# A change to a kernel

A Trainium2 kernel in raw Bass. Each change is traced through the code before it is run; then its result is given, and at the end why.

## The inputs

From the reference program:

~~~python
D_MODEL = 1024
BATCH = 1
SEQ = 256
DEPTH = 2
HEAD_DIM = 64
N_Q_HEADS = 8
N_KV_HEADS = 2
GQA_GROUP = N_Q_HEADS // N_KV_HEADS
ATTN_WIDTH = N_Q_HEADS * HEAD_DIM
KV_WIDTH = N_KV_HEADS * HEAD_DIM
QKV_COLS = ATTN_WIDTH + 2 * KV_WIDTH
CONV_WIDTH = D_MODEL - ATTN_WIDTH
IN_COLS = QKV_COLS + 3 * CONV_WIDTH
D_FF = 2752
BLOCK = 128
WINDOW = 128
N_BUCKETS = 32
MAX_DISTANCE = 128
GRID_W = 64
ROPE_THETA = 10000.0
SHORT_K = 3
HYENA_EMB = 33
HYENA_FILTER_WIDTH = 64
HYENA_MIN_DECAY = math.log(1e-2) / 0.3
HYENA_MAX_DECAY = math.log(1e-2) / 1.5
EPS = 1e-6
NEG_INF = -1e30
N_EVEN = (DEPTH + 1) // 2
N_ODD = DEPTH // 2
N_HEADS = D_MODEL // HEAD_DIM
A_HEADS = N_HEADS // 2
A_BRANCHES = ((128, 1), (512, 4), (2048, 16))
B_HEADS = N_HEADS - A_HEADS
B_Q_RANK = D_MODEL // 4
IDX_HEADS = 8
IDX_DIM = 32
TOPK_MAX = 256
C_HEADS = N_HEADS
C_KV_HEADS = C_HEADS // 8
C_WINDOW = 128
D_FF_2 = 2816
NUM_BUCKETS = 32
MAX_DISTANCE_2 = 2048
N_EVEN_2 = (DEPTH + 1) // 2
def setup_inputs(seed=0):
    out = dict(first_inputs(seed))
    for name, value in second_inputs(seed + 1).items():
        if name != "x":
            out[name + "_2"] = value
    return out
def setup_inputs(seed=0):
    import zlib
    import numpy as np
    out = dict(_drawn_inputs(seed))
    spreads = {}
    factors = {'rel_table': 2.869,
     'a_qk_g': 8.0,
     'a_sink': 8.0,
     'b_conv_b': 5.644,
     'c_qk_g': 8.0,
     'd_conv_b': 3.372,
     'd_f_b1': 3.349,
     'd_f_b2': 3.477,
     'd_f_b3': 3.146,
     'd_f_freq': 4.665,
     'final_g_2': 2.867,
     'hyb_cq_g_2': 4.24,
     'swa_sinks_2': 4.274}
    for name, (base, spread) in spreads.items():
        noise = np.random.default_rng([zlib.crc32(name.encode()), seed]).standard_normal(out[name].shape)
        drawn = base * np.exp(spread * noise) if base else spread * noise
        out[name] = __import__('jax').numpy.asarray(drawn.astype(out[name].dtype))
    for name, factor in factors.items():
        out[name] = (out[name] * factor).astype(out[name].dtype)
    return out
~~~

## The kernel

This version passes the check below. Parts that the changes do not touch are left out, as marked.

~~~python
import math
from contextlib import ExitStack
import numpy as np
import concourse.bass as bass
from concourse import mybir
F32 = mybir.dt.float32
BF16 = mybir.dt.bfloat16
F32R = mybir.dt.float32r
ALU = mybir.AluOpType
ACT = mybir.ActivationFunctionType
AX = mybir.AxisListType
P = 128
D = 1024
KD = D // P
S = 256
# ... lines 16 to 25 left out
NPAIR = 3
NDOWN = 3
MODR = 4
AHEAD = 2
LAG = 2
NMOD = 18
# ... lines 32 to 45 left out
def offsets(widths):
    at, out = 0, {}
    for name, w in widths.items():
# ... lines 49 to 51 left out
PAR_AT, PAR_W = offsets(PAR)
CST_AT, CST_W = offsets(CST)
CST0_AT, CST0_W = offsets(CST0)
STAGES = [("ffn", 66), ("ab", 26), ("ffn", 66), ("ffn", 66), ("cd", 26), ("ffn", 66),
          ("ffn", 66), ("hy", 33), ("ffn", 66), ("ffn", 66), ("sw", 18), ("ffn", 66)]
FIRST = []
_n = 0
for _kind, _blocks in STAGES:
    FIRST.append(_n)
    _n += -(-_blocks // 3)
NT = _n
def half(t):
    return any(kind == "ffn" and i < 6 and t == FIRST[i] + HALF for i, (kind, _) in enumerate(STAGES))
def split_groups():
    entry, steps, own, leave = [], {}, {}, {}
    for i, (kind, blocks) in enumerate(STAGES):
        f, after = FIRST[i], FIRST[i] + -(-blocks // 3)
        entry.append([(f, 2)] if kind != "ffn" else [(f + 1, 0), (f + 1, 1)] if i and STAGES[i - 1][0] != "ffn" else [])
        if kind == "ffn":
            for j in range(NFF):
                steps[i, j] = [(f + j + 2, b) for b in range(1 if half(f + j + 2) else 2)] + [(f + j, 2)]
            if i == 0:
                steps[0, 0] = []
        else:
            own[i] = [(f + 1, 2)] + [(t, b) for t in range(f + 2, after) for b in range(3) if 3 * (t - f) + b < blocks]
            leave[i] = [(after, 0), (after, 1)]
    return entry, steps, own, leave
ENTRY, STEPS, OWN, LEAVE = split_groups()
def smooth(i, j):
    return j >= (UNSHIFTED if i == 0 else 2 if i in RAW else 1 if i >= 6 else 0)
BEGIN = [(0, 0), (0, 1), (1, 0), (1, 1), (2, 0), (2, 1), (0, 2)]
SPLITS = list(BEGIN)
for _i, (_kind, _blocks) in enumerate(STAGES):
    SPLITS += ENTRY[_i]
    if _kind == "ffn":
        for _j in range(NFF):
            SPLITS += STEPS[_i, _j]
    else:
        SPLITS += OWN[_i] + LEAVE[_i]
SPLITS = [(t, b) for t, b in SPLITS if t < NT]
SPLIT_NO = {s: n + 1 for n, s in enumerate(SPLITS)}
assert len(SPLIT_NO) == len(SPLITS)
DOWN_NO = {t: n for n, t in enumerate(sorted(t for t, b in SPLITS if b == 2))}
DOWN_TRIPLES = sorted(DOWN_NO)
def spread(first, last, slots, less=0):
    blocks = [(g, k) for g in range(first, last) for k in range(KD)][:(last - first) * KD - less]
    cut = [len(blocks) * s // slots for s in range(slots + 1)]
    return [blocks[cut[s]:cut[s + 1]] for s in range(slots)]
# ... lines 100 to 135 stand in the diff
    return groups
LOADS = load_groups()
LAYER_AT, TAP_AT = (3, 6, 9), (12, 13, 14, 15)
MIXERS = {
    "ab": dict(chunks=18, values={5}),
    "cd": dict(chunks=18, values={5}),
    "hy": dict(chunks=23, values={8, 9, 10, 11, 18, 19, 20, 21}),
    "sw": dict(chunks=10, values={9}),
}
PAIRS = {
    "hy": [(c, 4 + c, 8 + c, (2 * c, 2 * c + 1), None, c) for c in range(4)]
          + [(c, 14 + c, 18 + c, (8 + 2 * c, 9 + 2 * c), None, 4 + c) for c in range(4)],
    "cd": [(c, 4, 5, None, None, c) for c in range(4)],
    "ab": [(18 + c, 4, 5, (c, c + 4), (c, c + 4), c) for c in range(4)],
    "sw": [(c, 8, 9, (c, c + 8), (8 + c, 16 + c), c) for c in range(8)],
}
CHUNKS = {
    "ab": [0, 1, 2, 3, 4, 5] + [c + g for g in range(4) for c in (10, 14, 6)],
    "cd": [0, 1, 2, 3, 4, 5, 10, 14, 11, 15, 12, 16, 13, 17, 6, 7, 8, 9],
    "sw": [8, 9] + list(range(8)),
}
PART = {"ab": {4: [4, 5], 5: [0]}, "hy": {7: [0], 8: [1], 9: [2], 10: [3]}, "sw": {4: [0], 5: [1], 6: [2], 7: [3], 8: [4], 9: [5]}}
EARLY = {"ab": [0, 1, 4, 5], "hy": [0, 1, 2, 3], "sw": [0, 1, 2, 3]}
CD_PLAIN = 6
AUX, WQB = 24, 23
CHUNKS["hy"] = [12, 13, 22, 0, 4, 8, 1, AUX, WQB, 5, 9, 2, 6, 10, 3, 7, 11, 14, 18, 15, 19, 16, 20, 17, 21]
HY_VALUES = [n for n, c in enumerate(CHUNKS["hy"]) if c in MIXERS["hy"]["values"]]
HY_OTHERS = [n for n, c in enumerate(CHUNKS["hy"]) if c < AUX - 1 and c not in MIXERS["hy"]["values"]]
HY_BANKED = [6] + list(range(9, 25))
def build(nc, stream, wmod, par, cst, cst0, xT, crow, out):
    scratch = nc.dram_tensor("bias_rows", (4, 16, 512), F32)
    with ExitStack() as ctx:
        def sb(name, shape, dt=F32):
            return ctx.enter_context(nc.sbuf_tensor(name, shape, dt))
        def sem(name):
            return ctx.enter_context(nc.semaphore(name))
        base = -(-nc.sbuf_base // 32) * 32
        room = [base]
        def take(size):
            at, room[0] = room[0], room[0] + -(-size // 32) * 32
            return at
        def at(name, offset, shape, dt=F32):
            return nc.alloc_sbuf_tensor_at(name, shape, dt, offset=offset)
        low_p_at, hi_p_at = take(NPAIR * 8192), take(NPAIR * 8192)
        low_d_at, hi_d_at = take(NDOWN * 4096), take(NDOWN * 4096)
# ... lines 181 to 186 left out
        land_p = at("land_p", low_p_at, [P, NPAIR, 2, D])
        low_p = at("low_p", low_p_at, [P, NPAIR, 2, D], F32R)
        hi_p = at("hi_p", hi_p_at, [P, NPAIR, 2, D], F32R)
        land_d = at("land_d", low_d_at, [P, NDOWN, D])
        low_d = at("low_d", low_d_at, [P, NDOWN, D], F32R)
        hi_d = at("hi_d", hi_d_at, [P, NDOWN, D], F32R)
# ... lines 193 to 200 left out
        modw = at("modw", modw_at, [P, MODR, D])
# ... lines 202 to 239 left out
        def hi_block(t, b):
            return hi_p[:, t % NPAIR, b, :] if b < 2 else hi_d[:, DOWN_NO[t] % NDOWN, :]
        def low_block(t, b):
            return low_p[:, t % NPAIR, b, :] if b < 2 else low_d[:, DOWN_NO[t] % NDOWN, :]
        def land_block(t, b):
            return land_p[:, t % NPAIR, b, :] if b < 2 else land_d[:, DOWN_NO[t] % NDOWN, :]
        def mod_slot(g, k):
            if g < 2 and k >= MODR:
                return biasT[:].rearrange("p h c -> p (h c)")[:, 2048 + (k - MODR) * D:2048 + (k - MODR + 1) * D]
            if (6, 4) <= (g, k) < (8, 0):
                return biasT[:].rearrange("p h c -> p (h c)")[:, 4096 + k % 2 * D:4096 + (k % 2 + 1) * D]
            return modw[:, k % MODR, :]
# ... lines 252 to 280 left out
        f_sq = f_taps.rearrange("p d t c -> p (d t) c")
        f_sum, f_dif = KI[:], KR[:]
        f_all = qb[:, 2:4, :].rearrange("p k s -> p (k s)")
        sig, act_in = gu[:, :, 0, :], gu[:, :, 1, :]
        norm_c = gu[:, 0].rearrange("p a s -> p (a s)")
        ucv = wide[:, 0:3072].rearrange("p (c s) -> p c s", s=S)
        ztok = wide[:, 3072:4096].rearrange("p (t c) -> p t c", t=TT)
        YR = wide[:, 4096:5120].rearrange("p (t c) -> p t c", t=TT)
        YN = wide[:, 5120:6144].rearrange("p (t c) -> p t c", t=TT)
        sqh = sq
        def fh(l):
            return spare[0:64, 2048 + l * S:2048 + (l + 1) * S]
        def ft(i):
            return spare[0:64, 4864 + i * S:4864 + (i + 1) * S]
        acc = ctx.enter_context(nc.psum_tensor("acc", [P, 4 * 512], F32))
        pwv = ctx.enter_context(nc.psum_tensor("pw", [P, (LAG + 1) * 512], F32))
        pw = [pwv[:, i * 512:(i + 1) * 512] for i in range(LAG + 1)]
        pssq = ctx.enter_context(nc.psum_tensor("pssq", [P, 512], F32))
        def sink_col(i):
            o = PAR_AT["sinkA"][0]
            return par_s[:, o + i:o + i + 1]
        def pa(name, i=0, w=1, rows=P):
            o, _ = PAR_AT[name]
            return par_s[0:rows, o + i:o + i + w]
        def cs(name, i=0, w=None, rows=P):
            o, full = CST_AT[name]
            return cst_s[0:rows, o + i:o + i + (full if w is None else w)]
        def c0(name, i=0, w=None, rows=P):
            o, full = CST0_AT[name]
            return late_s[0:rows, o - HOT + i:o - HOT + i + (full if w is None else w)]
        msk = cs("causal").rearrange("p (t s) -> p t s", t=TT)
        relu = cs("C", 0, 2048).rearrange("p (r b s) -> p r b s", r=2, b=4)
        accv = acc[:].rearrange("p (k s) -> p k s", s=S)
        def raw_bank(i, j):
            first = 2 if STAGES[i - 1][0] == "ab" else 0
            at = pwv[:, 0:1024] if j else acc[:, first * 512:first * 512 + 1024]
            return at.rearrange("p (b c) -> p b c", b=2)
        inv_bank = (acc[:, 1536:1536 + S], pw[0][:, 0:S], pw[1][:, 0:S], pw[2][:, 0:S])
        land_load = [sem(f"land_load{i}") for i in range(NPAIR)]
        down_load = [sem(f"down_load{i}") for i in range(NDOWN)]
        gains_set = sem("gains_set")
        hi_ready, lo_ready = sem("hi_ready"), sem("lo_ready")
        triple_used = sem("triple_used")
        mod_load = [sem(f"mod_load{i}") for i in range(2 * MODR)]
        mod_used = sem("mod_used")
        cond_in = sem("cond_in")
        taps_out = sem("taps_out")
        sums_set = sem("sums_set")
        spectrum_ready = sem("spectrum_ready")
        decay_in = sem("decay_in")
        mod_done = sem("mod_done")
        par_in, rest_in, cst_in, cst0_in, x_in = sem("par_in"), sem("rest_in"), sem("cst_in"), sem("cst0_in"), sem("x_in")
        ones_set = sem("ones_set")
        tab_step, sums_joined, fg_scaled = sem("tab_step"), sem("sums_joined"), sem("fg_scaled")
        cond_done = sem("cond_done")
        filt_mm, filt_dve, filt_act = sem("filt_mm"), sem("filt_dve"), sem("filt_act")
        rows_ready, rows_saved, bias_in = sem("rows_ready"), sem("rows_saved"), sem("bias_in")
        scaled, sum_ready, rsT_mm, rsT_ready = sem("scaled"), sem("sum_ready"), sem("rsT_mm"), sem("rsT_ready")
        sq_ready, ssq_ready = sem("sq_ready"), sem("ssq_ready")
        affine_ready, h_hi_ready, h_ready = sem("affine_ready"), sem("h_hi_ready"), sem("h_ready")
        gu_ready, silu_done, gated_ready = sem("gu_ready"), sem("silu_done"), sem("gated_ready")
        a_hi_ready, act_ready = sem("a_hi_ready"), sem("act_ready")
        x_updated, acc_done = sem("x_updated"), sem("acc_done")
        proj_mm, proj_evac = sem("proj_mm"), sem("proj_evac")
        mix_mm, mix_dve = sem("mix_mm"), sem("mix_dve")
        qk_ready, mask_ready = sem("qk_ready"), sem("mask_ready")
        dve_step = sem("dve_step")
        pair_s, pair_b, pair_e, pair_n = sem("pair_s"), sem("pair_b"), sem("pair_e"), sem("pair_n")
        pair_t, pair_c, pair_v = sem("pair_t"), sem("pair_c"), sem("pair_v")
        pair_oh, pair_o, conv_done = sem("pair_oh"), sem("pair_o"), sem("conv_done")
        conv_base, conv_evac, z_ready = sem("conv_base"), sem("conv_evac"), sem("z_ready")
        zt_mm, zt_copied, spec_mm, y_ready, inv_mm = sem("zt_mm"), sem("zt_copied"), sem("spec_mm"), sem("y_ready"), sem("inv_mm")
        rotg_set = sem("rotg_set")
        val_evac, qb_ready, no_sink_set = sem("val_evac"), sem("qb_ready"), sem("no_sink_set")
        cq_sq, cq_mm, cq_ready, idx_mm = sem("cq_sq"), sem("cq_mm"), sem("cq_ready"), sem("idx_mm")
        qidx_ready, wqb_mm, relu_done, relu_used, idx_scores = sem("qidx_ready"), sem("wqb_mm"), sem("relu_done"), sem("relu_used"), sem("idx_scores")
        root_ready, ln_done = sem("root_ready"), sem("ln_done")
        raw_hi_ready, raw_ready, shift_ready = sem("raw_hi_ready"), sem("raw_ready"), sem("shift_ready")
        bias_out, raw_scaled = sem("bias_out"), sem("raw_scaled")
        plain_hi_ready, plain_ready, shift0_ready = sem("plain_hi_ready"), sem("plain_ready"), sem("shift0_ready")
        bias0_mm, bias0_out = sem("bias0_mm"), sem("bias0_out")
        out_saved = sem("out_saved")
        ffn_no, proj_no = {}, {}
        nf = np_ = 0
        for i, (kind, _) in enumerate(STAGES):
            if kind == "ffn":
                ffn_no[i] = nf
# ... lines 368 to 372 left out
        for i, (kind, _) in enumerate(STAGES):
            if kind in PAIRS:
                pair_no[i] = n_pairs
                n_pairs += len(PAIRS[kind])
        NSTAGE = len(STAGES)
        kinds = [kind for kind, _ in STAGES]
        evac_no = {i: n - (12 if i > kinds.index("cd") else 0) - (8 if i > kinds.index("hy") else 0) for i, n in proj_no.items()}
        STAGE_OF = {kind: i for i, (kind, _) in enumerate(STAGES)}
        AFTER = [FIRST[i] + -(-blocks // 3) for i, (_, blocks) in enumerate(STAGES)]
        ROOT = {}
        for i, (kind, _) in enumerate(STAGES):
            ROOT["norm", i] = len(ROOT) + 1
            if kind == "cd":
                ROOT["filter"] = len(ROOT) + 1
            if kind in ("ab", "cd", "hy"):
                ROOT[kind] = len(ROOT) + 1
        ROOT["norm", NSTAGE] = len(ROOT) + 1
        def deferred(n):
            return 6 <= n < NSTAGE
        SUM_NO = {n: m + 1 for m, n in enumerate([n for n in range(NSTAGE) if n in RAW or n == 4 or 6 <= n])}
        JOINED = (1, NSTAGE)
        def hy_bank(n):
            if n < 6:
                return (pw[0][:], pw[1][:], acc[:, 0:512], acc[:, 512:1024], acc[:, 1024:1536], acc[:, 1536:2048])[n]
            return (pw[0][:], pw[1][:])[HY_BANKED.index(n) % 2]
        def pair_bank(kind, g):
            return 1024 if kind == "cd" else 1024 + g % 2 * 512
        def seen(kind, tt):
            return P if kind in ("hy", "sw") and tt == 0 else S
        def unit_rows(t):
            return P // 2 if half(t) else P
        def pair_buffer(kind, p, g):
            return pb_deep[p % 3] if kind in DEEP else (pb_cd if kind == "cd" else pb)[g % 2]
        DEEP = ("hy", "sw")
        HY_SPLITS = {p: OWN[STAGE_OF["hy"]][a + 1:b + 1] for p, a, b in ((0, 12, 13), (1, 13, 14), (2, 14, 16), (3, 16, 18), (4, 18, 20),
                                                                         (5, 20, 22), (6, 22, 24), (7, 24, 25), (8, 25, 26), (9, 26, 27))}
        SW_SPLITS = {p: OWN[STAGE_OF["sw"]][a + 1:b + 1] for p, a, b in ((0, 3, 5), (1, 5, 6), (2, 6, 7), (3, 7, 8), (4, 8, 9),
                                                                         (5, 9, 10), (7, 10, 11), (8, 11, 12))}
        block = ctx.enter_context(nc.Block())
        @block.sync
# ... lines 413 to 425 stand in the diff
                    if t - NPAIR < UNSHIFTED:
                        sp.wait_ge(bias0_mm, 1 if t == NPAIR else 2)
                    elif kinds[old] == "ffn":
                        sp.wait_ge(gu_ready, ffn_no[old] * NFF + t - NPAIR - FIRST[old] + 1)
                    else:
                        sp.wait_ge(triple_used, t - NPAIR + 1)
                w = D if half(t) else 2 * D
                sp.dma_start(land_p[:, t % NPAIR].rearrange("p b n -> p (b n)")[:, 0:w], stream[t, :, 0:w]).then_inc(land_load[t % NPAIR], 16)
            def load_down(t):
                n = DOWN_NO[t]
                if n >= NDOWN:
                    sp.wait_ge(triple_used, DOWN_TRIPLES[n - NDOWN] + 1)
                sp.dma_start(land_d[:, n % NDOWN], stream[t, :, 2 * D:3 * D]).then_inc(down_load[n % NDOWN], 16)
            load_pair(0)
            for k in range(2):
                load_mod(0, k)
            sp.dma_start(x[:], xT).then_inc(x_in, 16)
            sp.dma_start(par_s[:, 0:PAR_FIRST], par[:, 0:PAR_FIRST]).then_inc(par_in, 16)
            for k in range(2, KD):
                load_mod(0, k)
            load_pair(1)
            for k in range(4):
                load_mod(1, k)
            load_pair(2)
            load_down(0)
            for k in range(4, KD):
                load_mod(1, k)
# ... lines 453 to 461 stand in the diff
                    if i == 0 and n == 10:
                        sp.dma_start(par_s[:, PAR_FIRST:PAR_W], par[:, PAR_FIRST:PAR_W]).then_inc(rest_in, 16)
                        sp.dma_start(oh_s[0:99, :], cst0[0:99, 0:HOT // 2]).then_inc(cst0_in, 16)
                    if i == 0 and n == 15:
                        sp.dma_start(cst_s[:], cst).then_inc(cst_in, 16)
                    if i == 2 and n == 0:
                        sp.wait_ge(ssq_ready, 3)
                        sp.dma_start(late_s, cst0[:, HOT:CST0_W]).then_inc(decay_in, 16)
            for k, n in ((0, 2), (2, 2), (4, 2), (6, 1), (7, 1)):
                sp.wait_ge(affine_ready, KD * 6 + k + n)
                sp.dma_start(out[:, k:k + n, :], h[:, k:k + n, :]).then_inc(out_saved, 16)
            sp.wait_ge(out_saved, 80)
        @block.gpsimd
        def _(pool):
            g = nc.gpsimd
            g.memset(eps_col[:], EPS)
            g.memset(no_sink[:], 3e38).then_inc(no_sink_set, 1)
            g.memset(ones[:], 1.0).then_inc(ones_set, 1)
# ... lines 480 to 488 stand in the diff
            g.tensor_scalar(par_s[:, o2:o2 + 48], par_s[:, o2:o2 + 48], TWICE, None, ALU.mult).then_inc(gains_set, 1)
            tab = par_s[:, PAR_AT["tab1"][0]:PAR_AT["tab1"][0] + 24]
            table_step(1, g.tensor_copy(tab_b[:], tab))
            table_step(2, g.tensor_tensor(tab_r[:], tab, tab_b[:], ALU.subtract))
            table_step(3, g.tensor_copy(tab_b[32:64], tab_r[32:64]))
# ... lines 494 to 499 stand in the diff
            pool.wait_ge(rows_saved, 64)
            for sets, before in (([(0, 0, 8)], None), ([(1, 0, 8), (2, 8, 8)], "cd"), ([(3, 0, 16)], "hy")):
                if before == "cd":
                    pool.wait_ge(conv_done, 8)
                elif before == "hy":
                    pool.wait_ge(pair_b, pair_no[STAGE_OF["hy"]] + 8)
                for which, at, count in sets:
# ... lines 507 to 512 stand in the diff
            mm = nc.tensor.matmul
            def await_triple(t, blocks=3):
                pe.wait_ge(lo_ready, SPLIT_NO[t, blocks - 1])
            def product(o, lhs, rhs, start, stop):
                mm(o, lhs[0], rhs[0], start=start, stop=False, skip_group_check=True)
                return mm(o, lhs[1], rhs[1], start=False, stop=stop, skip_group_check=True)
            def weights(t, b, i, j, n=P):
                return [r(t, b)[:, i * n + j.start:i * n + j.stop] for r in (hi_block, low_block)]
            def hidden(k, j=slice(0, S)):
                return [h_hi[:, k, j], h_lo[:, k, j]]
            def filter_start():
                pe.wait_ge(tab_step, 6)
                pe.wait_ge(cst0_in, 16)
                for i, (o, n) in enumerate(((0, 8), (8, 8), (16, 8), (8, 16))):
                    mm(acc[0:n, i * 512:(i + 1) * 512], tab_b[0:99, o:o + n], oh_b[0:99, i * 512:(i + 1) * 512],
                       start=True, stop=True).then_inc(filt_mm, 1)
            def filter_layer(l):
                if l:
                    pe.wait_ge(filt_act, l)
                else:
                    pe.wait_ge(decay_in, 16)
                    pe.wait_ge(root_ready, ROOT["norm", 2])
                mm(pssq[0:64, 0:S], pa(("fw1", "fw2", "fw3")[l], 0, 64, 64 if l else 33), fh(l - 1) if l else c0("zT", rows=33),
                   start=True, stop=True).then_inc(filt_mm, 1)
            def filter_tap(n):
                pe.wait_ge(filt_act, 3)
                if n:
                    pe.wait_ge(taps_out, n)
                mm(pssq[:], fh(2)[:, (n % 2) * P:(n % 2 + 1) * P], pa("fw4", (n // 2) * 512, 512, 64),
                   start=True, stop=True).then_inc(filt_mm, 1)
            def filter_spectrum():
                pe.wait_ge(sums_set, 2)
                mm(pw[2][:], ones[:], f_all, start=True, stop=True).then_inc(filt_mm, 1)
                spectrum(f_sum, f_dif).then_inc(filt_mm, 1)
            def keep_busy(bank, count):
                for _ in range(count):
                    mm(bank[:, 0:P], ones[:], ones[:], start=True, stop=True)
            def spectrum(a, b):
                for c, src in enumerate((a, b)):
                    if c:
# ... lines 553 to 575 left out
            def ffn(i):
                f0, t0 = ffn_no[i] * NFF, FIRST[i]
# ... lines 578 to 634 left out
                def down(j, k):
# ... lines 636 to 645 left out
                    if k == KD - 1:
                        m.then_inc(triple_used, 1)
                    return m
                for j in range(NFF):
# ... lines 650 to 660 left out
                    elif j < 2 and i in RAW:
                        pe.wait_ge(act_ready, f0)
                        up_raw(j)
                    elif i and j == (2 if i in RAW else 0):
# ... lines 665 to 669 left out
                    for k in range(KD if j >= LAG else 0):
                        down(j - LAG, k)
                for b in range(4):
                    for j in range(NFF - LAG, NFF):
                        for k in (2 * b, 2 * b + 1):
                            m = down(j, k)
# ... lines 676 to 690 left out
            def chunk(i, kind, n):
                t, b = FIRST[i] + n // 3, n % 3
# ... lines 693 to 705 left out
                if CHUNKS[kind][n] in MIXERS[kind]["values"]:
                    for tt in range(TT):
                        for k in range(KD):
                            m = product(bank[:, tt * P:(tt + 1) * P], hidden(k, slice(tt * P, (tt + 1) * P)),
                                        weights(t, b, k, slice(0, P)), start=(tt == 0 and k == 0), stop=(k == KD - 1))
                            if n and b == tt == k == 0:
                                m.then_inc(triple_used, 1)
                else:
                    for k in range(KD):
# ... lines 715 to 718 left out
                        if n and b == k == 0:
                            m.then_inc(triple_used, 1)
                m.then_inc(proj_mm, 1)
            def pair_scores(i, kind, p):
                qc, kc, vc, bias, _, oc = PAIRS[kind][p]
# ... lines 724 to 726 left out
                elif g:
# ... lines 728 to 763 left out
            def pair_values(i, kind, p):
                qc, kc, vc, bias, _, oc = PAIRS[kind][p]
# ... lines 766 to 769 left out
                elif g >= 2:
# ... lines 771 to 783 left out
            def out_products(i, j, ks, first=0, last=KD - 1):
                n = STAGES[i][1] - KD + j
                t, b = FIRST[i] + n // 3, n % 3
                await_triple(t, b + 1)
                for k in ks:
                    m = product(out_bank(j), weights(t, b, k, slice(0, P)), [o_hi[:, k, :], o_lo[:, k, :]],
                                start=(k == first and j % 2 == 0), stop=(k == last))
                    if first == 4 and k == 4 and j == 0:
                        m.then_inc(triple_used, 1)
                return m
            def out_part(i, kind, p):
                for k in PART[kind].get(p, []):
# ... lines 796 to 801 left out
            def merge_rest(i, kind):
                g = pair_no[i] + len(PAIRS[kind])
                seen_ks = [k for ks in PART[kind].values() for k in ks]
                last = PAIRS[kind][-1][-1]
                low = [k for k in range(KD) if k not in seen_ks and k != last] + [last]
                high = [k for k in range(KD) if k not in EARLY[kind] and k != last] + [last]
# ... lines 808 to 814 left out
                out_products(i, 0, low, -1, last)
                m = out_products(i, 1, low, -1, last)
                if not ab:
                    m.then_inc(triple_used, 1)
                out_products(i, 2, low[0:1], -1, last).then_inc(acc_done, 1)
                m = out_products(i, 2, low[1:], -1, last)
                if ab:
                    m.then_inc(triple_used, 1)
                out_products(i, 3, low, -1, last).then_inc(acc_done, 1)
                m = out_products(i, 4, high, -1, last)
                if not ab:
                    m.then_inc(triple_used, 1)
                out_products(i, 5, high, -1, last).then_inc(triple_used if ab else acc_done, 1)
                m = out_products(i, 6, high[0:1], -1, last)
                if ab:
                    m.then_inc(acc_done, 1)
                out_products(i, 6, high[1:], -1, last)
                out_products(i, 7, high, -1, last).then_inc(triple_used, 1)
# ... lines 833 to 856 left out
            def first_chunks(i):
                await_triple(FIRST[i], 2)
                for k in range(KD):
                    pe.wait_ge(h_ready, KD * i + k + 1)
                    m = [product(pw[b][:, 0:S], weights(FIRST[i], b, k, slice(0, P)), hidden(k), start=(k == 0), stop=(k == KD - 1))
                         for b in range(2)]
                for last in m:
                    last.then_inc(proj_mm, 1)
# ... lines 865 to 910 left out
            def z_spectrum(jt):
# ... lines 912 to 916 left out
                for c in range(2):
                    for tt in range(TT):
                        m = mm((pw[0], pw[1], pw[2], pssq)[2 * jt + c][:], cs("CS"[c], tt * 256 + jt * P, P), ztok[:, tt, :],
                               start=(tt == 0), stop=(tt == TT - 1))
                        if jt == c == tt == 0:
                            m.then_inc(triple_used, 1)
                m.then_inc(spec_mm, 1)
            def inverse(jt, cts):
                pe.wait_ge(y_ready, jt + 1)
                for ct in cts:
                    for n, (src, tab) in enumerate(((YR, "Ci"), (YN, "Si"))):
# ... lines 928 to 931 left out
            def merge_cd(i):
                lead = STAGES[i][1] - KD
                def out(j, ks):
                    n = lead + j
                    t, b = FIRST[i] + n // 3, n % 3
# ... lines 937 to 944 left out
                    if KD - 1 in ks and (b == 2 or j == KD - 1):
                        m.then_inc(triple_used, 1)
# ... lines 947 to 996 left out
            def indexer(i):
                t, b = FIRST[i] + 7 // 3, 7 % 3
# ... lines 999 to 1010 left out
            def queries_b(i):
                t, b = FIRST[i] + 8 // 3, 8 % 3
# ... lines 1013 to 1074 left out
            for i, (kind, blocks) in enumerate(STAGES):
# ... lines 1076 to 1095 left out
        def _(act):
# ... lines 1097 to 1101 left out
            def bias_rows():
                act.wait_ge(rest_in, 16)
                for which, n in enumerate((8, 8, 8, 16)):
                    act.wait_ge(filt_mm, which + 1)
                    fn(f_rows[0:n, which, :], acc[0:n, which * 512:(which + 1) * 512], ACT.Copy, scale=8.0).then_inc(rows_ready, 1)
# ... lines 1107 to 1112 left out
            def inverse_root(what, dst, src, scale):
                fn(dst, src, ACT.Ln, scale=scale, bias=eps_col[:, 0:1]).then_inc(ln_done, 1)
                act.wait_ge(ln_done, ROOT[what])
# ... lines 1116 to 1200 left out
            def split_high(group):
                for t, b in group:
                    if t >= NT:
# ... lines 1204 to 1206 left out
                    if b < 2:
                        act.wait_ge(land_load[t % NPAIR], 16 * (t // NPAIR + 1))
                    else:
                        act.wait_ge(down_load[DOWN_NO[t] % NDOWN], 16 * (DOWN_NO[t] // NDOWN + 1))
# ... lines 1211 to 1213 left out
            def silu(f, j):
                r = unit_rows(FIRST[i] + j)
# ... lines 1216 to 1219 left out
                elif i in RAW and j < 2:
# ... lines 1221 to 1223 left out
                elif deferred(i):
# ... lines 1225 to 1278 left out
            def mixer_sw(i):
                t = FIRST[i] + 2
                own_high(i, t - 1)
                own_high(i, t)
                for p in range(11):
# ... lines 1284 to 1289 left out
                    split_high(SW_SPLITS.get(p, []))
                split_high(LEAVE[i])
            def mixer_ab(i):
                t = FIRST[i] + 2
# ... lines 1294 to 1335 left out
            def mixer_cd(i):
                t = FIRST[i] + 2
# ... lines 1338 to 1393 left out
            def mixer_hy(i):
                t = FIRST[i]
# ... lines 1396 to 1428 left out
                for p in range(11):
# ... lines 1430 to 1437 left out
                    split_high(HY_SPLITS.get(p, []))
                split_high(LEAVE[i])
            for i, (kind, blocks) in enumerate(STAGES):
# ... lines 1441 to 1462 left out
            norm(NSTAGE)
        @block.vector
        def _(dve):
            v = nc.vector
            steps = [0]
            def done(ins):
                steps[0] += 1
                ins.then_inc(dve_step, 1)
                dve.wait_ge(dve_step, steps[0])
            def sinks():
                dve.wait_ge(rest_in, 16)
                done(v.tensor_scalar(neg_sink[:], par_s[:, PAR_AT["sinkA"][0]:PAR_AT["sinkA"][0] + 24], -1.0, None, ALU.mult))
            def filter_layer(l):
                dve.wait_ge(filt_mm, 5 + l)
                done(v.tensor_scalar(ft(0), pssq[0:64, 0:S], pa("fb", l, 1, 64), pa("ff", 0, 1, 64), ALU.add, ALU.mult))
                done(v.tensor_scalar(ft(1), ft(0), 1 / (2 * math.pi), MAGIC, ALU.mult, ALU.add))
                done(v.tensor_scalar(ft(1), ft(1), MAGIC, None, ALU.subtract))
                done(v.scalar_tensor_tensor(ft(2), ft(1), -TWO_PI_HI, ft(0), ALU.mult, ALU.add))
                done(v.scalar_tensor_tensor(ft(2), ft(1), -TWO_PI_LO, ft(2), ALU.mult, ALU.add))
                v.tensor_scalar(ft(0), ft(2), 3.1415925, -3.1415925, ALU.min, ALU.max).then_inc(filt_dve, 1)
            def filter_tap(n):
                dve.wait_ge(filt_mm, 8 + n)
                v.tensor_tensor(f_taps[:, n // 2, n % 2, :], pssq[:], c0("decay", (n % 2) * 512, 512), ALU.mult).then_inc(taps_out, 1)
            def filter_sums():
                dve.wait_ge(taps_out, 4)
                done(v.memset(f_taps[0:1, 1, 0, :], 0.0))
                v.tensor_tensor(f_sum, f_taps[:, 0], f_taps[:, 1], ALU.add)
                v.tensor_tensor(f_dif, f_taps[:, 1], f_taps[:, 0], ALU.subtract).then_inc(sums_set, 1)
            def filter_squares():
                dve.wait_ge(filt_act, 4)
                done(v.tensor_tensor(f_sq[:, 0:2, :], f_sq[:, 0:2, :], f_sq[:, 2:4, :], ALU.add))
                v.tensor_tensor(f_all, f_sq[:, 0, :], f_sq[:, 1, :], ALU.add).then_inc(sums_set, 1)
            def filter_spectrum():
                dve.wait_ge(root_ready, ROOT["filter"])
                dve.wait_ge(filt_mm, 13)
                for jt in range(TT):
                    v.tensor_tensor(KR[:, jt, :], acc[:, jt * 512:(jt + 1) * 512], norm_c, ALU.mult)
                    ins = v.tensor_tensor(KI[:, jt, :], acc[:, (2 + jt) * 512:(3 + jt) * 512], norm_c, ALU.mult)
                ins.then_inc(spectrum_ready, 1)
            def mod_block(g, k):
                if g < 2:
                    dve.wait_ge(mod_load[k], 16 * (g + 1))
                else:
                    dve.wait_ge(mod_load[k % MODR], (g - 1) * (16 * KD // MODR) + 16 * (k // MODR + 1))
                if k == 0 and g >= 2:
                    dve.wait_ge(mod_done, g - 1)
                v.scalar_tensor_tensor(mod_slot(g, k), mod_slot(g, k), 1.0, condb[:], ALU.mult, ALU.mult,
                                       accum_out=macc[:, g % 2, k:k + 1]).then_inc(mod_used, 1)
                if k == KD - 1:
                    o = PAR_AT["bmod"][0]
                    dve.wait_ge(mod_used, g * KD + KD)
                    v.tensor_tensor(modT[:, g, :], macc[:, g % 2, :], par_s[:, o + g * KD:o + (g + 1) * KD],
                                    ALU.add).then_inc(mod_done, 1)
            def mods(i, n):
                for g, k in MOD_AT[i][n] if i in MOD_AT else []:
                    mod_block(g, k)
            def mods_ab(back, b=2):
                for g, k in MOD_AB[back, b]:
                    mod_block(g, k)
            def low_half(n, k):
                dve.wait_ge(h_hi_ready, KD * n + k + 1)
                v.scalar_tensor_tensor(h_lo[:, k, :], x[:, k, :], pa("ng2", (n - 6) * KD + k), h_hi[:, k, :],
                                       ALU.mult, ALU.subtract).then_inc(h_ready, 1)
            def norm_deferred(n):
                kind = STAGES[n][0]
                dve.wait_ge(sq_ready, KD * n + KD)
                done(v.tensor_tensor(sq[:, 0:4, :], sq[:, 0:4, :], sq[:, 4:8, :], ALU.add))
                done(v.tensor_tensor(sq[:, 0:2, :], sq[:, 0:2, :], sq[:, 2:4, :], ALU.add))
                v.tensor_tensor(sq[:, 0, :], sq[:, 0, :], sq[:, 1, :], ALU.add).then_inc(sum_ready, 1)
                split_low(ENTRY[n])
                if kind == "ffn":
                    split_low(STEPS[n, 0])
                if kind == "hy":
                    split_low(OWN[n][0:1])
                dve.wait_ge(root_ready, ROOT["norm", n])
            def raw_low(n, k):
                dve.wait_ge(raw_hi_ready, KD * RAW.index(n) + k + 1)
                v.scalar_tensor_tensor(raw_lo[:, k, :], x[:, k, :], ada[:, 0, k:k + 1], raw_hi[:, k, :],
                                       ALU.mult, ALU.subtract).then_inc(raw_ready, 1)
            def raw_out(n, j):
                dve.wait_ge(gu_ready, ffn_no[n] * NFF + j + 1)
                v.tensor_tensor(gu[:, j], raw_bank(n, j)[:, :, 0:S],
                                rs[:].unsqueeze(1).to_broadcast([P, 2, S]), ALU.mult).then_inc(raw_scaled, 1)
                v.tensor_copy(bsb[:, 2 * j:2 * j + 2], raw_bank(n, j)[:, :, S]).then_inc(bias_out, 1)
            def norm_raw(n):
                dve.wait_ge(sq_ready, KD * n + KD)
                done(v.tensor_tensor(sq[:, 0:4, :], sq[:, 0:4, :], sq[:, 4:8, :], ALU.add))
# ... lines 1550 to 1634 left out
            def split_low(group):
                for t, b in group:
                    if t >= NT:
# ... lines 1638 to 1667 left out
            def residual(i):
                if kinds[i] != "ab":
                    residual_gate(i)
                for k in range(KD):
                    if k % 2 == 0 and k < KD - 2:
                        dve.wait_ge(acc_done, 3 * i + k // 2 + 1)
                    elif k == KD - 2:
                        dve.wait_ge(triple_used, AFTER[i])
# ... lines 1676 to 1705 left out
            def ffn(i):
                f0, t0 = ffn_no[i] * NFF, FIRST[i]
                def gated_raw(j):
                    dve.wait_ge(bias_out, 2 * RAW.index(i) + j + 1)
                    dve.wait_ge(silu_done, f0 + j + 1)
                    dve.wait_ge(triple_used, t0 + j - LAG)
# ... lines 1712 to 1718 left out
                def gated_plain(j):
# ... lines 1720 to 1726 left out
                    if j > LAG:
                        dve.wait_ge(triple_used, j - LAG)
# ... lines 1729 to 1737 left out
                def gated(j):
# ... lines 1739 to 1753 left out
                    if t0 + j > LAG:
                        dve.wait_ge(triple_used, t0 + j - LAG)
# ... lines 1756 to 1771 left out
                    elif j or not deferred(i):
# ... lines 1773 to 1781 left out
            def head_norms(i):
# ... lines 1783 to 1786 left out
                own_low(i, FIRST[i] + 3)
# ... lines 1788 to 1792 left out
            def pair_bias(i, kind, p):
# ... lines 1794 to 1803 left out
                elif g >= 2:
# ... lines 1805 to 1836 left out
            def mixer_sw(i):
                t, n0 = FIRST[i] + 2, proj_no[i]
                def evac(n):
# ... lines 1840 to 1846 left out
                    elif n == 0:
# ... lines 1848 to 1862 left out
                for p in range(11):
# ... lines 1864 to 1873 left out
                    split_low(SW_SPLITS.get(p - 1, []))
                split_low(LEAVE[i])
            def mixer_cd(i):
                t = FIRST[i] + 2
# ... lines 1878 to 1970 left out
            def mixer_hy(i):
                t = FIRST[i]
# ... lines 1973 to 2066 left out
                for p in range(4, 11):
# ... lines 2068 to 2074 left out
                    if p > 4:
                        split_low(HY_SPLITS.get(p - 1, []))
# ... lines 2077 to 2087 left out
            def mixer_ab(i):
                t = FIRST[i] + 2
# ... lines 2090 to 2127 left out
            for i, (kind, blocks) in enumerate(STAGES):
# ... lines 2129 to 2133 left out
                elif kind == "sw":
                    mixer_sw(i)
                elif kind == "ab":
                    mixer_ab(i)
                elif kind == "cd":
# ... lines 2139 to 2143 left out
def _constants():
# ... lines 2145 to 2192 left out
    for s, b in enumerate((both, causal_bucket, causal_bucket, causal_bucket)):
# ... lines 2194 to 2202 left out
FIRST_SCALE = [1, 0] + list(range(2, NMOD))
# ... lines 2204 to 2238 left out
def _stream(a):
    f = np.float32
    blocks = np.zeros((NT, 3, P, D), f)
    flat = blocks.reshape(NT * 3, P, D)
# ... lines 2243 to 2245 left out
    def ffn(t, w1, w3, w2):
        if not half(t + HALF):
            for b, w in enumerate((w1, w3)):
# ... lines 2249 to 2251 left out
        whole = [j for j in range(NFF) if j != HALF]
        last = P * len(whole)
        for b, w in enumerate((w1, w3)):
            blocks[[t + j for j in whole], b] = tiles(w[:, :last])
        blocks[t + HALF, 0] = tiles(np.concatenate([w1[:, last:], w3[:, last:]], axis=1))[0]
        blocks[[t + j for j in whole], 2] = w2[:last].reshape(len(whole), P, D)
        blocks[t + HALF, 2] = np.concatenate([w2[last:], w2[last:]])
# ... lines 2259 to 2264 left out
    order = iter(((0, 0), (0, 1), (1, 0), (1, 1)))
    order2 = iter(((0, 0), (0, 1), (1, 0), (1, 1)))
    for i, (kind, _) in enumerate(STAGES):
        t = FIRST[i]
# ... lines 2269 to 2279 left out
        elif kind == "hy":
# ... lines 2281 to 2291 left out
        at = 3 * t
# ... lines 2293 to 2296 left out
    return np.ascontiguousarray(blocks.transpose(0, 2, 1, 3)).reshape(NT, P, 3 * D)
def kernel(**inputs):
    import concourse.bacc as bacc
    from concourse.bass_utils import run_bass_kernel_spmd
    a = {name: np.asarray(value) for name, value in inputs.items()}
    cst, cst0 = _constants()
    wmod = np.ascontiguousarray(a["w_mod"].reshape(2, D, 9, KD, P).transpose(0, 2, 3, 4, 1).reshape(NMOD, KD, P, D)[FIRST_SCALE])
    arrays = dict(
        stream=_stream(a), wmod=wmod, par=_params(a), cst=cst, cst0=cst0,
# ... lines 2306 to 2309 left out
    args = [nc.dram_tensor(name, arr.shape, F32, kind="ExternalInput").ap() for name, arr in arrays.items()]
# ... lines 2311 to 2315 left out
~~~

## The check

Each version is built for the chip and then run in the instruction-level simulator with its race detector on. The run must end, and the outputs must be finite and agree with the reference within bounds. A version can fail by a data race, a semaphore race, a deadlock, NaN or inf, wrong values, a read of memory that it has not written, or a refusal by the build. The simulator fills memory that was never written with NaN and refuses most reads of bytes that still belong to an earlier tile.

## Change 1, to the kernel above

~~~diff
--- before.py
+++ after.py
@@ -100,36 +100,22 @@
 MOD_AT = {0: [[]] * 3 + spread(2, 7, 18, 4) + [[]], 2: [[]] * 3 + spread(8, 12, 17) + [[]] * 2,
           3: [[]] * 3 + spread(12, 17, 17) + [[]] * 2, 5: [[]] * 3 + spread(17, 18, 18) + [[]]}
 RAW = (2, 3, 5)
+MOD_FIRST = {min(some[0] for some in MOD_AT[i] if some): i for i in (2, 5)}
 SHIFT0 = {1: [(1, k) for k in range(4)], 2: [(1, k) for k in range(4, KD)]}
 _ab = iter([(6, k) for k in range(4, KD)] + [(7, k) for k in range(KD)])
 MOD_AB = {(back, b): [next(_ab) for _ in range(count)] for back, b, count in AB_MODS}
 def load_groups():
-    pair_end, down_end, taken = {}, {}, {}
+    pair_end, down_end = {}, {}
     for i, (kind, blocks) in enumerate(STAGES):
         f = FIRST[i]
         for n in range(-(-blocks // 3)):
             pair_end[f + n] = 3 * (f + n) + (2 if kind == "ffn" else 3.2)
             down_end[f + n] = min(3 * (f + n) + 9.0, 3 * (f + NFF) + 0.02 * n) if kind == "ffn" else 3 * (f + n) + 3.2
-    for (back, b), some in MOD_AB.items():
-        for g, k in some:
-            taken[g, k] = 3 * FIRST[1] + {2: 4.5, 3: 6.0, 8: 21.0}[back]
-    freed = [(pair_end[t - NPAIR], 0, "pair", t) for t in range(NPAIR, NT)]
-    freed += [(down_end[DOWN_TRIPLES[n - NDOWN]] if n >= NDOWN else 0, 0, "down", t) for t, n in DOWN_NO.items() if n]
-    for i in MOD_AT:
-        for j, some in enumerate(MOD_AT[i]):
-            for g, k in some:
-                taken[g, k] = 3 * (FIRST[i] + j) + 2.6
-    for i in MOD_AT:
-        if i == 2:
-            for g, k in ((g, k) for some in MOD_AB.values() for g, k in some):
-                freed.append((max(3 * FIRST[1] + 0.1, taken[g - (k < 2), (k - 2) % KD] + 0.1), 1, "mod", (g, k)))
-        for j, some in enumerate(MOD_AT[i]):
-            for g, k in some:
-                early = 3 * (FIRST[i] + max(j - 3, 0)) + 2.7
-                freed.append((max(early, taken.get((g - (k < MODR), (k - MODR) % KD), 0) + 0.1), 1, "mod", (g, k)))
-    freed.sort(key=lambda load: load[0:2])
+    freed = [(pair_end[t - NPAIR], "pair", t) for t in range(NPAIR, NT)]
+    freed += [(down_end[DOWN_TRIPLES[n - NDOWN]] if n >= NDOWN else 0, "down", t) for t, n in DOWN_NO.items() if n]
+    freed.sort(key=lambda load: load[0])
     groups = {(i, n): [] for i, (_, blocks) in enumerate(STAGES) for n in range(-(-blocks // 3))}
-    for at, _, what, which in freed:
+    for at, what, which in freed:
         t = int(at // 3)
         i = max(i for i in range(len(STAGES)) if FIRST[i] <= t)
         groups[i, t - FIRST[i]].append((what, which))
@@ -413,13 +399,9 @@
         def _(sp):
             sp.dma_start(condb[:], bass.AP(crow.tensor, 0, [[0, P], [1, D]])).then_inc(cond_in, 16)
             def load_mod(g, k):
-                held = 2 * MODR if g * KD + k < 2 * KD + MODR else 2 if (6, 4) <= (g, k) < (8, 0) else MODR
-                if g * KD + k >= held:
-                    sp.wait_ge(mod_used, g * KD + k - held + 1)
-                for i in (2, 5):
-                    if (g, k) == min(some[0] for some in MOD_AT[i] if some):
-                        sp.wait_ge(triple_used, FIRST[i])
-                sp.dma_start(mod_slot(g, k), wmod[g, k]).then_inc(mod_load[k if g < 2 else k % MODR], 16)
+                if g * KD + k >= KD + MODR:
+                    sp.wait_ge(mod_used, g * KD + k - KD - MODR + 1)
+                sp.dma_start(mod_slot(g, k), wmod[g, k]).then_inc(mod_load[k], 16)
             def load_pair(t):
                 if t >= NPAIR:
                     old = max(i for i in range(NSTAGE) if FIRST[i] <= t - NPAIR)
@@ -453,9 +435,7 @@
             for i, (kind, blocks) in enumerate(STAGES):
                 for n, t in enumerate(range(FIRST[i], AFTER[i])):
                     for what, which in LOADS[i, n]:
-                        if what == "mod":
-                            load_mod(*which)
-                        elif what == "pair":
+                        if what == "pair":
                             load_pair(which)
                         else:
                             load_down(which)
@@ -480,9 +460,18 @@
             def table_step(n, ins):
                 ins.then_inc(tab_step, 1)
                 pool.wait_ge(tab_step, n)
+            def load_mods(first, last):
+                for n in range(first, last):
+                    g, k = n // KD, n % KD
+                    held = 2 * MODR if n < 2 * KD + MODR else 2 if 6 * KD + 4 <= n < 8 * KD else MODR
+                    pool.wait_ge(mod_used, n - held + 1)
+                    if (g, k) in MOD_FIRST:
+                        pool.wait_ge(triple_used, FIRST[MOD_FIRST[g, k]])
+                    pool.dma_start(mod_slot(g, k), wmod[g, k]).then_inc(mod_load[k % MODR], 16)
             o1, o2 = PAR_AT["ng1"][0], PAR_AT["ng2"][0]
             pool.wait_ge(par_in, 16)
             g.tensor_scalar(par_s[:, o1:o1 + 48], par_s[:, o1:o1 + 48], TWICE, None, ALU.mult).then_inc(gains_set, 1)
+            load_mods(2 * KD, 4 * KD)
             pool.wait_ge(rest_in, 16)
             g.tensor_scalar(ng63[:], par_s[:, o2:o2 + 48], ONCE, None, ALU.mult).then_inc(gains_set, 1)
             pool.wait_ge(gains_set, 2)
@@ -494,6 +483,7 @@
             table_step(4, g.tensor_copy(tab_b[64:96], tab_r[64:96]))
             table_step(5, g.tensor_tensor(tab_r[64:96], tab_r[64:96], tab_b[64:96], ALU.subtract))
             table_step(6, g.tensor_copy(tab_b[64:96], tab_r[64:96]))
+            load_mods(4 * KD, 7 * KD)
             pool.wait_ge(rows_ready, 4)
             for which, n in enumerate((8, 8, 8, 16)):
                 pool.dma_start(scratch[which, 0:n, :], f_rows[0:n, which, :]).then_inc(rows_saved, 16)
@@ -507,6 +497,10 @@
                     pool.dma_start(biasT[:, at:at + count, :],
                                    bass.AP(scratch, which * 16 * 512, [[1, P], [512, count], [1, 384]])
                                    ).then_inc(bias_in, 16)
+                if before is None:
+                    load_mods(7 * KD, 17 * KD)
+                elif before == "cd":
+                    load_mods(17 * KD, 18 * KD)
             pool.wait_ge(bias_in, 64)
         @block.tensor
         def _(pe):
~~~

### Trace

1. The hunks in order:
 - `MOD_FIRST` is added; it maps the smallest (g,k) of `MOD_AT[2]` and `MOD_AT[5]` to its stage.
 - `load_groups` loses its "mod" entries and its tie key; only "pair" and "down" loads remain on sync.
 - Sync `load_mod` now serves only g<2. Its wait becomes `mod_used >= g*KD+k-KD-MODR+1`, and only from `g*KD+k >= KD+MODR`. It increments `mod_load[k]`.
 - The sync stage loop loses its "mod" branch.
 - gpsimd gains `load_mods`, called for n = 16..31, 32..55, 56..135 and 136..143. It touches `mod_slot`, `wmod`, `mod_used`, `triple_used` and `mod_load[k % MODR]`.

2. `MOD_FIRST`. `MOD_AT[2]` holds g 8..11, so its minimum is (8,0), mapped to 2. `MOD_AT[5]` holds g 17, so its minimum is (17,0), mapped to 5. The old code waited for `triple_used` at `FIRST[i]` on the same two keys. The new line `pool.wait_ge(triple_used, FIRST[MOD_FIRST[g, k]])` is equal to it.

3. Load groups. Pair and down loads keep their `at` values. Ties formerly carried priority 0 for both kinds and 1 for mods, and the sort is stable, so the relative order of pair and down is unchanged. Each pair slot still waits for its own reader. This closes.

4. Pool semaphore values. For (2,0), n=16, the increment goes to `mod_load[0]`. That semaphore has had 16 from (0,0) and 16 from (1,0), so it reaches 48. The consumer waits for `(g-1)*32+16*(k//4+1)` = 32+16 = 48. For (2,4), the count is 64 and the wait is 32+32 = 64. For (17,7), on `mod_load[3]`, the wait is 512+32 = 544. The loads are 2 from g<2 and 2 for each of 16 later groups, 34 in all, and 34*16 = 544. The totals agree.

5. Pool slot reuse.
 - (2,0) waits `mod_used >= 9`, meaning (1,0) was consumed; both use `modw[:,0]`.
 - n=19 waits 12, meaning (1,3).
 - n=20 has held 4 and waits 17, meaning (2,0).
 - (6,4), n=52, has held 2 and waits 51. Its slot is `biasT` columns 4096..5119, last used in g<2.
 - (6,6), n=54, waits 53, meaning (6,4).
 - (8,0), n=64, has held 4 and waits 61. The `modw[:,0]` user before it is (6,0), number 49.
 
 Pool reuse is ordered by `mod_used`, which the vector instruction itself increments.

6. Does the pool queue block something needed for its own progress? `load_mods(2*KD, 4*KD)` ends with n=31 waiting `mod_used >= 28`. After the 16 blocks of g<2, that is 12 blocks into `MOD_AT[0]`, whose 36 blocks lie over 18 slots from slot 3. The ng63 scaling and the table steps come after it. `filter_start` needs `tab_step` 6, and its call site is left out. The call for n 32..55 ends with n=55 waiting `mod_used >= 54`, meaning (6,5), which belongs to `MOD_AB` in stage 1. The bias rows are saved after that. `mods_ab(back, b)` is called at lines left out, and so is the bias wait. The estimate in the removed code puts the first `MOD_AB` uses at 4.5 past the start of that stage, but nothing printed settles a cycle. This stays open as a possible hang.

7. The biasT loads against the mod slots. The first bias set writes heads 0..7, columns 0..3071, and is issued after n=55. By then `mod_used` is at least 54, so the g<2 slots in columns 2048..3071 are spent. The "cd" sets write up to column 6143 after `load_mods(7*KD, 17*KD)`, where n=135 waits 132, past every (6,4)..(7,7) use. This closes.

8. Sync `load_mod` for g=0. n = 0..7 go to `modw[:,0..3]` and to `biasT` columns 2048..6143, as `2048 + (k - MODR) * D` gives. That is exactly eight slots: 16*384 = 6144 columns, so no room lies beyond them. No wait is needed on first use, before or after.

9. Sync `load_mod` for g=1. The old `held` was 8, so (1,0), n=8, waited `mod_used >= 1`. Now `if g * KD + k >= KD + MODR:` reads 8 >= 12, which is false. No wait is made for (1,0), (1,1), (1,2) or (1,3). (1,0) writes `mod_slot(1,0)` = `modw[:, 0, :]`, the same bytes as (0,0).

10. Could something else on the sync queue order it? Between load (0,7) and load (1,0) stands only `load_pair(1)`. Its guard `if t >= NPAIR` is 1 >= 3, so it does not wait. Before that the queue holds `load_pair(0)`, the x load and the par load, none with a wait. So (1,0) is issued without regard to the landing of (0,0) or to its use. The Trainium skill's DMA page says that two DMAs through the same engine are not ordered in their writes, and that only a wait on the completion semaphore orders them. The two writes of `modw[:,0]` are therefore unordered.

11. The reader. `mod_block(0,0)` waits `mod_load[0] >= 16`, then reads and rewrites `mod_slot(0,0)` in place, with `mod_used` incremented afterwards. The (1,0) transfer waits for none of this, so it can write during or before the vector access. It needs `condb` too, which is loaded first and then passes through work in lines left out; that can only delay the reader relative to the DMA.

12. (1,4)..(1,7). n=12 waits `mod_used >= 1`, but its slot, `biasT` column 2048, was used by (0,4), whose consumption is `mod_used` 5. n=15 waits 4 while its slot needs 8. Each is four short. That is a second group of the same unordered accesses.

13. The same gap hits the semaphore. `mod_load[0]` gets 16 from (0,0) and 16 from (1,0) with both possibly in flight, so the wait for 16 can be met by a mixture of increments. The skill's DMA page warns of exactly this for two DMAs sharing one semaphore. It is a semaphore race as well. The overlap of the two DMA writes exists as soon as (1,0) is issued, whereas the ambiguous wait belongs to the later vector block.

14. Weighing. The pool part is sound in its counts, with an ordering question in unseen lines. The sync part lacks the wait of `mod_used` for eight loads, on every schedule, at the very start of the kernel. It yields a write over unread data in `modw[:,0..3]`, a semaphore ambiguity on the same loads, and perhaps wrong values. The first to be met should be the data race between the (1,0) load and the (0,0) load or its vector use; a semaphore race report is the nearest alternative.

Verdict before the run: it fails with a data race (chance of passing: 3 in 100).

### Result

The version failed with a data race.

~~~text
RaceCondition: Single-core race (core 0)
WRITE(modw_63) without proper synchronization with prior op WRITE(modw_63) that updates mod_load0 to 16, but this WRITE only waited on mod_load0 >= 0. Both are SDMA packets (numbered per (queue, engine) ring, over the whole run, in the order their producers registered them): prior is packets on HWDGE queue of SP (qSPDynamicHW) engines 0,1,2,3,4,5,6,7,8,9,10,11,12,13,14,15 (#2 on engine 0); current is packets on HWDGE queue of SP (qSPDynamicHW) engines 0,1,2,3,4,5,6,7,8,9,10,11,12,13,14,15 (#13 on engine 0): same ring (engine 0), but no packet from #2 up to (not including) #13 carries DMB or WB [cut]
Prior Instruction I-83 :  SP DMACopy out=[dt.float32@modw_63_set:[[4096, 128], [1, 1024]]] in=[dt.float32@wmod_set:[[1024, 128], [1, 1024]]] queue=qSPDynamicHW mode=Copy oob_is_err=True cce_op=AluOpType.bypass single_packet=False ant_dge_precooked=True  update:S[mod_load0]+=16
Current Instruction I-94 :  SP DMACopy out=[dt.float32@modw_63_set:[[4096, 128], [1, 1024]]] in=[dt.float32@wmod_set+1048576:[[1024, 128], [1, 1024]]] queue=qSPDynamicHW mode=Copy oob_is_err=True cce_op=AluOpType.bypass single_packet=False ant_dge_precooked=True  update:S[mod_load0]+=16
~~~

## Trying a fix

Steps 9, 10 and 12 found it. I-83 and I-94 are the `wmod` loads of (0,0) and (1,0) into `modw[:, 0]`, both on `mod_load0`; "only waited on mod_load0 >= 0" reflects the missing `mod_used` wait. The message is cut after "WB". Repair: hold eight loads, `KD`, instead of twelve.

~~~diff
--- before.py
+++ after.py
@@ -400,6 +400,6 @@
             sp.dma_start(condb[:], bass.AP(crow.tensor, 0, [[0, P], [1, D]])).then_inc(cond_in, 16)
             def load_mod(g, k):
-                if g * KD + k >= KD + MODR:
-                    sp.wait_ge(mod_used, g * KD + k - KD - MODR + 1)
+                if g * KD + k >= KD:
+                    sp.wait_ge(mod_used, g * KD + k - KD + 1)
                 sp.dma_start(mod_slot(g, k), wmod[g, k]).then_inc(mod_load[k], 16)
             def load_pair(t):
~~~

Loads 8 to 15 now wait for `mod_used` 1 to 8, so each (1,k) follows the use of (0,k), as before the change; slot and semaphore are both covered. Sync keeps its old order, so this wait adds no new cycle. The moved loads remain on gpsimd. The remaining risk is step 6: table steps and bias rows now stand behind `mod_used` 28 and 54, and left-out call sites could turn that into a deadlock. Chance of passing: 80 in 100.

The patched version stopped with an error in the simulator.

~~~text
RuntimeError: Attempt to update semaphore #110 mod_load0 in software dma but it must start at 0 and instead its value is 32
~~~

### A second try, on top of the first

The first fault is gone, and another that it hid now shows: the repaired wait let the run reach a load issued by gpsimd. A software DMA's semaphore must start at 0, a rule the Trainium skill's DMA page also gives for first DMA use. `mod_load0` holds 32: 16 from (0,0) and 16 from (1,0), both issued by sync. The message names no load; the first that gpsimd puts on that semaphore is (2,0), n=16. The change's line `pool.dma_start(mod_slot(g, k), wmod[g, k])` set it off by going on with sync's semaphore. `mod_load[1]`, `mod_load[2]` and `mod_load[3]` carry the same slip. The repair needs four semaphores that only gpsimd's loads raise, and a vector count without the g<2 share: `g - 2` in place of `g - 1`. Moving the loads back to sync would undo the change.

~~~diff
--- before.py
+++ after.py
@@ -309,4 +309,5 @@
         triple_used = sem("triple_used")
         mod_load = [sem(f"mod_load{i}") for i in range(2 * MODR)]
+        mod_late = [sem(f"mod_late{i}") for i in range(MODR)]
         mod_used = sem("mod_used")
         cond_in = sem("cond_in")
@@ -468,5 +469,5 @@
                     if (g, k) in MOD_FIRST:
                         pool.wait_ge(triple_used, FIRST[MOD_FIRST[g, k]])
-                    pool.dma_start(mod_slot(g, k), wmod[g, k]).then_inc(mod_load[k % MODR], 16)
+                    pool.dma_start(mod_slot(g, k), wmod[g, k]).then_inc(mod_late[k % MODR], 16)
             o1, o2 = PAR_AT["ng1"][0], PAR_AT["ng2"][0]
             pool.wait_ge(par_in, 16)
@@ -1498,5 +1499,5 @@
                     dve.wait_ge(mod_load[k], 16 * (g + 1))
                 else:
-                    dve.wait_ge(mod_load[k % MODR], (g - 1) * (16 * KD // MODR) + 16 * (k // MODR + 1))
+                    dve.wait_ge(mod_late[k % MODR], (g - 2) * (16 * KD // MODR) + 16 * (k // MODR + 1))
                 if k == 0 and g >= 2:
                     dve.wait_ge(mod_done, g - 1)
~~~

All four new semaphores start at 0. The wait for (2,0) becomes 16, for (2,4) 32 and for (17,7) 480+32 = 512, which is 32 loads of 16. Slot reuse still rests on `mod_used`. Four more semaphores are taken; by the printed declarations and number 110 for `mod_load0`, the last stays well below 256. A left-out wait on `mod_load` for later groups, or the queue order of step 6, could still cause a deadlock; both weigh moderately. Chance of passing: 77 in 100.

The patched version passed the check.

The run confirms both waits and the separate semaphores in the simulator; the patched version was not run on a chip. The patch cures both faults. No overlap beyond the kernel's former order is given up, the moved loads stay on gpsimd, and the cost is four semaphores. "The remaining risk is step 6" in the first forecast was false: the starting value of `mod_load0` was another.

## Why change 1 failed

The deciding rule is the one cited in step 10: the same engine or queue does not order two DMAs' writes; a completion wait does. Before the change, `held = 2 * MODR` made (1,k) wait for the use of (0,k), and the Vector instruction behind that use had itself waited for the landing.

A chip could be harmed: nothing stops (1,0) from replacing weights before Vector reads (0,0). For (1,4) to (1,7) the wait was four short, likely the same harm; not run.

The second fault has its own rule: a software DMA's semaphore must be 0 at the first software DMA that uses it. The simulator applies it to a software DMA, even on a semaphore that hardware DMAs have already raised in good order. Correct counts and ordered waits do not meet it; a semaphore that only gpsimd's loads raise does.

The trace in hindsight. The forecast was right. Steps 9 and 10 decided it, naming the exact pair of loads and the missing wait.

Step 14 overstates one point: "The sync part lacks the wait of `mod_used` for eight loads". Four, (1,0) to (1,3), have none; (1,4) to (1,7) wait for 1 to 4 where 5 to 8 are needed, as step 12 has it.

Step 4 counted the shared semaphores rightly, but missed that gpsimd's loads may not start on one that sync had raised. The second run showed this.

Step 6 rested on left-out lines. The patched version keeps the Pool order and `mod_used` waits of the change, so its doubt about a hang is settled for the simulator. The semaphore race of step 13 was not reported by a run; the patched version lacks it, since (1,k) is issued only after (0,k) was used. The same wait removes the step 12 shortfall.

To carry over. When a slot-reuse wait in a prefetch is rewritten, recount the physical slots and check, for every reload of a slot, that the waited value covers the use of that slot's previous load, since the queue does not order two DMA writes. When loads move to gpsimd, give them semaphores that still stand at 0 at the first such load, most simply ones that nothing else raises, and recount the waits from 0.
